# A change to a kernel

A Trainium2 kernel in Tile. Each change is traced through the code before it is run; then its result is given, and at the end why.

## The inputs

From the reference program:

~~~python
D_MODEL = 1024
BATCH = 1
SEQ = 512
DEPTH = 2
CTX_LEN = 256
GRID_W = 64
BLOCK_Q = 128
ROPE_THETA = 10000.0
EPS = 1e-6
GROUP_W = D_MODEL // 4
D_MIX = 4 * GROUP_W
POOL_WINDOWS = (2, 4, 8, 16)
POOL_GC = GROUP_W // len(POOL_WINDOWS)
GQA_HEADS = 4
GQA_KV_HEADS = 2
GQA_HD = GROUP_W // GQA_HEADS
HY_ORDER = 2
HY_C = GROUP_W
HY_BANDS = 8
HY_EMB = 1 + 2 * HY_BANDS
HY_FW = 64
HY_DIRS = 2
HY_DECAY_TARGET = 1e-2
HY_FAST_PCT = 0.3
HY_SLOW_PCT = 1.5
MLA_HEADS = 4
MLA_Q_RANK = D_MODEL // 4
MLA_KV_RANK = D_MODEL // 8
MLA_NOPE = GROUP_W // MLA_HEADS
MLA_ROPE = MLA_NOPE // 2
MLA_V = GROUP_W // MLA_HEADS
N_EXPERTS = 16
EC_CAPACITY = 2
EXPERT_FF = D_MODEL // 2
COL_SIZES = (GQA_KV_HEADS * GQA_HD, GQA_KV_HEADS * GQA_HD, MLA_KV_RANK, MLA_ROPE,
             GQA_HEADS * GQA_HD, MLA_Q_RANK, GROUP_W, (HY_ORDER + 1) * HY_C)
COL_SPLITS = tuple(sum(COL_SIZES[:i + 1]) for i in range(len(COL_SIZES) - 1))
IN_COLS = sum(COL_SIZES)
~~~

The reference program's inputs, by name, type and shape:

~~~text
x: float32 [1, 512, 1024]
c: float32 [1, 1024]
ctx: float32 [1, 256, 1024]
c_ctx: float32 [1024]
norm1_g: float32 [2, 1024]
norm2_g: float32 [2, 1024]
w_mod: float32 [2, 1024, 6144]
b_mod: float32 [2, 6144]
w_in: float32 [2, 1024, 1952]
w_out: float32 [2, 1024, 1024]
pool_w: float32 [2, 4, 64, 64]
pool_scale: float32 [2, 256]
gqa_qnorm_g: float32 [2, 64]
gqa_knorm_g: float32 [2, 64]
hy_conv_w: float32 [2, 3, 768]
hy_conv_b: float32 [2, 768]
hy_f_w1: float32 [2, 17, 64]
hy_f_b1: float32 [2, 64]
hy_f_w2: float32 [2, 64, 64]
hy_f_b2: float32 [2, 64]
hy_f_w3: float32 [2, 64, 1024]
hy_freq: float32 [2, 64]
hy_bias: float32 [2, 2, 256]
mla_cq_g: float32 [2, 256]
mla_w_uq: float32 [2, 256, 384]
mla_ckv_g: float32 [2, 128]
mla_w_ukv: float32 [2, 128, 512]
mla_qnorm_g: float32 [2, 96]
mla_knorm_g: float32 [2, 96]
router_w: float32 [2, 1024, 16]
exp_w_gate: float32 [2, 16, 1024, 512]
exp_w_up: float32 [2, 16, 1024, 512]
exp_w_down: float32 [2, 16, 512, 1024]
~~~

## The kernel

This version passes the check below. Parts that the changes do not touch are left out, as marked.

~~~python
import math
from contextlib import ExitStack
from itertools import chain
import numpy as np
import concourse.bass as bass
import concourse.tile as tile
from concourse import mybir
F32 = mybir.dt.float32
F32R = mybir.dt.float32r
U32 = mybir.dt.uint32
AF = mybir.ActivationFunctionType
OP = mybir.AluOpType
AX = mybir.AxisListType
D = 1024
SEQ = 512
CTX = 256
NT = SEQ + CTX
DEPTH = 2
EPS = 1e-6
N_EXP = 16
GRID_W = 64
GROUPS = [[(128, 256), (0, 128)], [(416, 672)], [(256, 416)], [(672, 928)], [(928, 1184)],
          [(1184, 1440)], [(1440, 1696)], [(1696, 1952)]]
GW = [sum(b - a for a, b in g) for g in GROUPS]
PADW = 816
def blocks_(a):
    k, n = a.shape
    return np.ascontiguousarray(a.reshape(k // 128, 128, n).transpose(1, 0, 2).reshape(128, -1)).astype(np.float32)
# ... lines 29 to 35 left out
    sel16 = (p[:, None] % 32 == np.arange(16)[None, :]).astype(f32)
# ... lines 37 to 39 left out
    def rope(width):
        m = width // 4
        inv = 10000.0 ** (-np.arange(m) / m)
        c, s = np.zeros((SEQ, width)), np.zeros((SEQ, width))
        for h in range(2):
            ang = (pos[h].astype(f32)[:, None] * inv.astype(f32)[None, :]).astype(f32).astype(np.float64)
            o = h * width // 2
            c[:, o:o + m], c[:, o + m:o + 2 * m] = np.cos(ang), np.cos(ang)
            s[:, o:o + m], s[:, o + m:o + 2 * m] = -np.sin(ang), np.sin(ang)
        return [a.reshape(4, 128, width).transpose(1, 0, 2).reshape(128, -1) for a in (c, s)]
# ... lines 50 to 89 left out
SMALL = dict(b_mod=48, norm1_g=8, norm2_g=8, pool_scale=2, conv_w=18, conv_b=6, hy_bias=4, cq_g=2, ckv_g=1)
SMALLW = dict(router=128, pool_w=256, w_uq=768, w_ukv=512)
def offsets(d):
    o, r = 0, {}
    for k, n in d.items():
        r[k] = (o, o + n)
        o += n
    return r, o
SO, SN = offsets(SMALL)
WO, WN = offsets(SMALLW)
# ... lines 100 to 104 left out
    def cols(v):
        return np.asarray(v).reshape(-1, 128).T
# ... lines 107 to 109 left out
    def kblocks(w):
        n = w.shape[-1]
        return np.ascontiguousarray(w.reshape(w.shape[0], 8, 128, n).transpose(0, 2, 1, 3)).reshape(w.shape[0], 128, 8 * n)
# ... lines 113 to 149 left out
    def __init__(self):
        self.active = []
    def add(self, gen):
        self.active.append(gen)
    def tick(self, n=1):
        for _ in range(n):
            for g in list(self.active):
                if next(g, self) is self:
                    self.active.remove(g)
    def drain(self):
        while self.active:
            self.tick()
class Block:
    RING = 3
    FLIGHT = 3
    def __init__(self, ctx, tc, I, out, dbg=None):
        self.ctx, self.tc, self.nc, self.I, self.out = ctx, tc, tc.nc, I, out
        self.dbg = dbg or {}
        nc = self.nc
        enter = ctx.enter_context
        self.const = enter(tc.tile_pool(name="const", bufs=1))
        self.work = enter(tc.tile_pool(name="work", bufs=2))
        self.ring = enter(tc.tile_pool(name="ring", bufs=self.RING))
        self.ps = enter(tc.tile_pool(name="ps", bufs=1, space=bass.MemoryType.PSUM))
        self.dram = enter(tc.tile_pool(name="dram", bufs=1, space=bass.MemoryType.DRAM))
        self.run()
    def pool(self, name, bufs=1, side=None):
        kw = {"side": side} if side else {}
        return self.tc.tile_pool(name=name, bufs=bufs, reuse_waits="tile", **kw)
    def ps1(self):
        return self.ps.tile([128, 512], F32, name="b1", tag="b1", bufs=4)
    def ps2(self):
        return self.ps.tile([128, 1024], F32, name="b2", tag="b2", bufs=2)
    def dump(self, key, ap, where=None):
        if key in self.dbg:
            o = self.dbg[key]
            self.nc.sync.dma_start(o if where is None else o[where], ap)
    def load(self, src, width=2048):
        t = self.ring.tile([128, 2048], F32, name="ringt", tag="ringt")
        self.nc.sync.dma_start(t[:, :width], src)
        return t
    def run(self):
        nc, I = self.nc, self.I
        c = self.const
        self.cst = c.tile([128, I["cst"].shape[1]], F32, name="cst")
# ... lines 195 to 197 left out
        self.sel16 = self.cst[:, 130:146]
# ... lines 199 to 209 left out
        self.ones = c.tile([128, 128], F32, name="ones")
        nc.vector.memset(self.ones, 1.0)
        self.eps = c.tile([128, 1], F32, name="eps")
        nc.vector.memset(self.eps, EPS)
        self.invn = c.tile([128, 9], F32, name="invn")
# ... lines 215 to 219 left out
        self.xs = [d.tile([n, D], F32, name=f"xs{i}") for i, n in enumerate((SEQ, CTX))]
        self.xh = [d.tile([n, D], F32, name=f"xh{i}") for i, n in enumerate((SEQ, CTX))]
        self.spec = {(l, s): d.tile([2, 128, 2 if s == "l" else 1, 2, 2, 256], F32, name=f"spec{l}{s}")
                     for l in range(2) for s in ("l", "c") if (l, s) != (1, "c")}
        self.sqn = {k: c.tile([128, 4], F32, name=f"sqn{k[0]}{k[1]}") for k in self.spec}
        self.mrow = [d.tile([48, 2, 128], F32, name=f"mrow{l}") for l in range(2)]
        cT = c.tile([128, 8, 2], F32, name="cT")
        nc.sync.dma_start(cT, I["cT"].rearrange("p (k s) -> p k s", s=2))
        self.scT = c.tile([128, 8, 32], F32, name="scT")
# ... lines 229 to 244 left out
    def load_small(self, l):
        nc, I, c = self.nc, self.I, self.const
        self.small[l] = c.tile([128, SN], F32, name="small", tag="small", bufs=2)
        nc.gpsimd.dma_start(self.small[l], I["small"][l])
    def sm(self, l, k):
        a, b = SO[k]
        return self.small[l][:, a:b]
    def modulation(self, l):
# ... lines 253 to 255 left out
        mod = self.const.tile([128, 96], F32, name="modT", tag="modT", bufs=2)
        self.modT[l] = mod
        bm = self.sm(l, "b_mod")
        for j in range(12):
# ... lines 260 to 266 left out
            part = self.work.tile([128, 512], F32, name="part", tag="part")
# ... lines 268 to 279 left out
        row = self.work.tile([96, 128], F32, name="mrow", tag="mrow", bufs=1)
# ... lines 281 to 283 left out
    def mod_cols(self, l, seg, s):
        return self.modT[l].rearrange("p (g k s) -> p g k s", g=6, s=2)[:, seg, :, s]
    def scale_shift(self, l, which):
        nc = self.nc
        A = self.const.tile([128, 2, 8], F32, name=f"A{which}", tag=f"A{which}", bufs=2)
        B = self.const.tile([128, 2, 8], F32, name=f"B{which}", tag=f"B{which}", bufs=2)
        g = self.sm(l, f"norm{which}_g")
        base = 3 * (which - 1)
        for s in range(2):
            nc.vector.scalar_tensor_tensor(A[:, s], self.mod_cols(l, base + 1, s), 1.0, g, op0=OP.add, op1=OP.mult)
            nc.vector.tensor_copy(B[:, s], self.mod_cols(l, base, s))
        return A, B
    def filter_loads(self, p):
        nc, I = self.nc, self.I
        self.feats = p.tile([17, NT], F32, name="feats")
        nc.scalar.dma_start(self.feats, I["feats"])
        self.fw = p.tile([128, 1283], F32, name="fsm")
        nc.scalar.dma_start(self.fw, I["fsm"])
        self.decay = p.tile([128, 6, 256], F32, name="decay")
        nc.scalar.dma_start(self.decay, I["decay"].rearrange("p (b c) -> p b c", c=256))
        self.tabs = {}
        for s, nb, n in (("l", 4, SEQ), ("c", 2, CTX)):
            self.tabs[s] = p.tile([128, 2, 2, nb // 2, n // 2], F32, name="fdft" + s)
            nc.scalar.dma_start(self.tabs[s], I["fdft" + s].rearrange("p (x r b f) -> p x r b f", x=2, r=2, b=nb // 2))
    def filter_mlp(self, p):
        nc, w = self.nc, self.fw
        sc = p.tile([128, 3], F32, name="fsc")
# ... lines 311 to 314 left out
        for st in range(2):
# ... lines 316 to 318 left out
            u = p.tile([128, NT], F32, name="fu", tag="fu")
            nc.scalar.activation(u, pt[:, :NT], AF.Identity, bias=sc[:, st:st + 1], scale=sc[:, 2:3])
            k = p.tile([128, NT], F32, name="fk", tag="fk")
            nc.vector.tensor_scalar(k, u, magic, magic, op0=OP.add, op1=OP.subtract)
            nc.vector.tensor_tensor(u, u, k, op=OP.subtract)
            h = p.tile([128, NT], F32, name="fh", tag="fh", bufs=2)
            nc.scalar.activation(h, u, AF.Sin, scale=6.283184)
            src, K = h, 128
        t = p.tile([128, 512], F32, name="fws", tag="fws")
# ... lines 328 to 333 left out
    def filters(self, p):
        hid, w3, decay, tabs = self.hid, self.w3, self.decay, self.tabs
        for l in range(DEPTH):
            for s, nb, n, o0 in (("l", 4, SEQ, 0), ("c", 2, CTX, 512)):
                if (l, s) not in self.spec:
                    continue
                self.filter_spectrum(p, hid[l][:, o0:o0 + n], w3[l], decay[:, (o0 // 128):(o0 // 128) + nb],
                                     tabs[s], nb, n, self.spec[l, s], self.sqn[l, s])
    def filter_spectrum(self, p, hid, w3, decay, tab, nb, n, spec, sqn):
        nc = self.nc
        EO = p.tile([128, 4, 1024], F32, name="fEO", tag="fEO", bufs=2)
        acc = p.tile([128, 1024], F32, name="facc", tag="facc", bufs=2)
        half = nb // 2
        for b in range(nb):
# ... lines 348 to 355 left out
            if not b:
                z = p.tile([1, 512], F32, name="fz", tag="fz")
# ... lines 358 to 360 left out
            dst = acc if not b else p.tile([128, 1024], F32, name="fs", tag="fs", bufs=1)
# ... lines 362 to 364 left out
        for f in range(half):
            for ri in range(2):
# ... lines 367 to 371 left out
                od = p.tile([128, 512], F32, name="fod", tag="fod", bufs=2)
                nc.scalar.activation(od, pa[:, 512:1024], AF.Copy)
                t = p.tile([128, 2, 2, 256], F32, name="fsp", tag="fsp", bufs=2)
# ... lines 375 to 385 left out
    def layer(self, l, mod, npg, xh):
# ... lines 387 to 392 left out
        self.smw = self.const.tile([128, WN], F32, name="smallw", tag="smallw")
# ... lines 394 to 403 left out
        def alloc(i, ks):
            p = otp[i].__enter__()
            for h in range(2):
                t = p.tile([128, len(ks), wid], F32R, name=f"oT{h}")
                for j, k in enumerate(ks):
                    self.oT[h][k] = t[:, j]
        alloc(0, (0, 1))
        with ExitStack() as rows_stack:
            with self.pool("hT", side="right") as hp:
                hT = [hp.tile([128, 8, NT], F32R, name=f"hT{i}") for i in range(2)]
# ... lines 414 to 416 left out
                G = rows.tile([128, 6, 512], F32, name="rowsG")
                MQ = rows.tile([128, 6, 384], F32, name="rowsMQ")
                MK = rows.tile([128, 6, 384], F32, name="rowsMK")
                MV = rows.tile([128, 6, 256], F32, name="rowsMV")
                self.G, self.MQ, self.MK, self.MV = G, MQ, MK, MV
                self.rsq = rows.tile([128, 6, 12], F32, name="rsq")
                cvg = self.pool("cv")
                cvp = cvg.__enter__()
                self.cv = cvp.tile([128, 6, wid], F32, name="cv")
                hyg = self.pool("hyt")
                hyt = hyg.__enter__().tile([128, 2048], F32, name="dftf")
# ... lines 428 to 439 left out
        with self.pool("ring2") as r2p:
# ... lines 441 to 444 left out
            self.xn = xp.tile([128, nb, D], F32, name="xn")
# ... lines 446 to 455 left out
    def xsrc(self, l):
        return [self.I["xin"][0:SEQ], self.I["xin"][SEQ:NT]] if l == 0 else self.xs
    def gain_tables(self, l):
        nc, c = self.nc, self.const
        gr = c.tile([128, 320], F32, name="gr", tag="gr")
        nc.gpsimd.dma_start(gr, self.I["gains"][l][None, :].to_broadcast([128, 320]))
        self.gr = gr
        self.tG = c.tile([128, 4, 2, 2, 64], F32, name="tG", tag="tG")
        self.tM = c.tile([128, 4, 2, 2, 32], F32, name="tM", tag="tM")
        for tab, rp, go, w in ((self.tG, self.ropeG, (0, 64), 64), (self.tM, self.ropeM, (128 + 64, 224 + 64), 32)):
# ... lines 466 to 474 left out
    def conv_tables(self, l, last):
        nc, c = self.nc, self.const
        self.cw, self.cb, self.hb = {}, {}, {}
        for s in ("l",) if last else ("l", "c"):
            q = self.sqn[l, s]
            rs = c.tile([128, 4], F32, name="rsn" + s, tag="rsn" + s)
            nc.vector.reciprocal(rs, q)
            w = c.tile([128, 3, 6], F32, name="cw" + s, tag="cw" + s)
            b = c.tile([128, 6], F32, name="cb" + s, tag="cb" + s)
            h = c.tile([128, 2, 2], F32, name="hb" + s, tag="hb" + s)
# ... lines 485 to 492 left out
    def split(self, hi, lo, src, eng="act"):
        nc = self.nc
        if eng == "act":
            nc.scalar.activation(hi, src, AF.Copy)
        else:
            nc.vector.tensor_copy(hi, src)
        nc.vector.tensor_tensor(lo, src, hi.bitcast(F32), op=OP.subtract)
    def rstd(self, out, ss, n):
        nc = self.nc
        nc.scalar.activation(out, ss, AF.Sqrt, bias=self.eps, scale=1.0 / n)
        nc.vector.reciprocal(out, out)
    def norm_load(self, l, p):
        nc = self.nc
        out = []
        for s, nb in ((0, 4), (1, 2)):
            for b in range(nb):
                x = p.tile([128, D], F32, name="xrow", tag="xrow", bufs=6)
                nc.gpsimd.dma_start(x, self.xsrc(l)[s][128 * b:128 * b + 128])
                j = p.tile([128, D], F32, name="junk", tag="junk", bufs=1)
                ss = self.work.tile([128, 1], F32, name="ss", tag="ss", bufs=4)
                nc.scalar.activation(j, x, AF.Square, accum_out=ss)
                r = self.work.tile([128, 1], F32, name="rs", tag="rs", bufs=4)
                self.rstd(r, ss, D)
                d = p.tile([128, 128], F32, name="diag", tag="diag", bufs=6)
# ... lines 517 to 520 left out
    def norm1(self, l, hT, xh, A1, B1):
        nc, p = self.nc, self.npool
        for s, b0, nb in ((0, 0, 4), (1, 4, 2)):
            o = 128 * b0
            w = 128 * nb
            for k in range(8):
# ... lines 527 to 533 left out
                h32 = p.tile([128, 512], F32, name="h32", tag="h32", bufs=3)
                nc.vector.tensor_scalar(h32[:, :w], pt[:, :w], a, b, op0=OP.mult, op1=OP.add)
                (nc.gpsimd if k % 2 else nc.vector).tensor_tensor(lo, h32[:, :w], hi.bitcast(F32), op=OP.subtract)
    def project_in(self, l, hT, last, side):
# ... lines 538 to 540 left out
        wp, rp = wpg.__enter__(), rpg.__enter__()
        def split_group(g):
            w = self.load(self.I[f"win{g}"][l], 8 * GW[g])
            n = GW[g]
            hi, lo = [], []
            for k in range(8):
                a = wp.tile([128, 256], F32R, name="whi", tag="whi", bufs=8)
                b = wp.tile([128, 256], F32R, name="wlo", tag="wlo", bufs=8)
                self.split(a[:, :n], b[:, :n], w[:, n * k:n * k + n])
                hi.append(a[:, :n])
                lo.append(b[:, :n])
            return hi, lo
        def tok_major(hi, lo, b, n):
            pt = self.ps1()
            t = slice(128 * b, 128 * b + 128)
            for k in range(8):
                nc.tensor.matmul(pt[:, :n], hT[0][:, k, t], hi[k], start=k == 0, stop=False)
                nc.tensor.matmul(pt[:, :n], hT[0][:, k, t], lo[k], start=False, stop=False)
                nc.tensor.matmul(pt[:, :n], hT[1][:, k, t], hi[k], start=False, stop=k == 7)
            return pt
        def col_major(hi, lo, c, ctx):
            pt = self.ps2()
            cs = slice(128 * c, 128 * c + 128)
            for k in range(8):
                for w, h, first, end in ((hi, 0, True, False), (lo, 0, False, False), (hi, 1, False, True)):
                    for a, b in ((0, 512), (512, 768)) if ctx else ((0, 512),):
                        nc.tensor.matmul(pt[:, a:b], w[k][:, cs], hT[h][:, k, a:b],
                                         start=first and k == 0, stop=end and k == 7)
            return pt
        blocks = list(range(6))
        qblocks = list(range(4)) if last else blocks
        pipe = Pipe()
        order = [2, 3, 0, 1]
        w = {order[0]: split_group(order[0])}
        for x, g in enumerate(order):
            hi, lo = w.pop(g)
            todo = qblocks if g == 3 else blocks
            for b in todo:
# ... lines 579 to 583 left out
                else:
                    pt = tok_major(hi, lo, b, n)
                    if g == 2 or g == 3:
                        raw = rp.tile([128, 256], F32, name="raw", tag="raw", bufs=3)
# ... lines 588 to 600 left out
        up = self.up = upg.__enter__().tile([128, 2, PADW], F32, name="up")
# ... lines 602 to 627 left out
    def rope_add(self, p, dst, src, tab, b, heads, m, tag):
        nc = self.nc
        w = 4 * m
        C = tab[0][:, None, :].to_broadcast([128, heads, w])
        t = p.tile([128, heads, w], F32, name="rt" + tag, tag="rt" + tag, bufs=2)
# ... lines 633 to 641 left out
    def gqa_rows(self, l, p, b, has_q):
# ... lines 643 to 645 left out
        X = self.G[:, b, 128:512].rearrange("p (h d) -> p h d", d=64)
        sq = p.tile([128, 6, 64], F32, name="sqg", tag="sqg", bufs=1)
        nc.scalar.activation(sq[:, :nh], X[:, :nh], AF.Square)
        rs = self.rsq[:, b, 0:nh]
        nc.vector.tensor_reduce(rs, sq[:, :nh], axis=AX.X, op=OP.add)
        self.rstd(rs, rs, 64)
        K = X[:, 0:2]
        nc.vector.tensor_tensor(K, K, rs[:, 0:2][:, :, None].to_broadcast([128, 2, 64]), op=OP.mult)
        for i, (h0, h1) in enumerate(((0, 2), (2, 6))):
            if i and not has_q:
                continue
            Y = X[:, h0:h1]
# ... lines 658 to 664 left out
    def low_rank(self, l, p, raw, parts, gain, n):
        nc = self.nc
        st = self.work.tile([128, 2], F32, name="mst", tag="mst", bufs=4)
        jk = p.tile([128, 256], F32, name="mjk", tag="mjk", bufs=1)
# ... lines 669 to 671 left out
        rr = self.work.tile([128, 1], F32, name="mrr", tag="mrr", bufs=4)
        self.rstd(rr, st[:, 0:1], n)
        yield
        pt = self.ps1()
# ... lines 676 to 678 left out
        xT = p.tile([128, 2, 128], F32, name="mxT", tag="mxT", bufs=2)
# ... lines 680 to 683 left out
    def mla_k_rows(self, l, p, b, raw):
        nc = self.nc
        st, rr, xT = yield from self.low_rank(l, p, raw, ((0, 128), (128, 160)), self.sm(l, "ckv_g"), 128)
# ... lines 687 to 689 left out
        K = self.MK[:, b].rearrange("p (h d) -> p h d", h=4)
# ... lines 691 to 693 left out
        sq = p.tile([128, 4, 96], F32, name="sqm", tag="sqm", bufs=1)
        nc.scalar.activation(sq[:, :, 0:64], K[:, :, 0:64], AF.Square)
        rk = self.work.tile([128, 4], F32, name="mrk", tag="mrk", bufs=2)
# ... lines 697 to 702 left out
        kr = p.tile([128, 1, 32], F32, name="mkr", tag="mkr", bufs=2)
# ... lines 704 to 710 left out
    def mla_q_rows(self, l, p, b, raw):
        nc = self.nc
        st, rr, xT = yield from self.low_rank(l, p, raw, ((0, 256),), self.sm(l, "cq_g"), 256)
# ... lines 714 to 717 left out
        Q = self.MQ[:, b].rearrange("p (h d) -> p h d", h=4)
        nc.scalar.activation(self.MQ[:, b], pq[:, :384], AF.Copy, scale=rr)
        sq = p.tile([128, 4, 96], F32, name="sqm", tag="sqm", bufs=1)
        nc.scalar.activation(sq, Q, AF.Square)
        rs = self.rsq[:, b, 6:10]
        nc.vector.tensor_reduce(rs, sq, axis=AX.X, op=OP.add)
# ... lines 724 to 754 left out
        def step(new=None):
            queue.insert(0, new)
            for g in queue:
                if g is not None:
                    next(g, None)
            del queue[2:]
            side.tick()
# ... lines 762 to 770 left out
    def attend(self, p, kind, pair, i, ks, qs):
# ... lines 772 to 774 left out
        P = {h: self.probs(p, kind, qs[h], ks[h], i, kb, self.rsq[:, i, (2 if kind == "g" else 6) + h:][:, 0:1])
# ... lines 776 to 788 left out
    def t_raw(self, srcs, w):
        pt = self.ps1()
        for i, s in enumerate(srcs):
            self.nc.tensor.transpose(pt[:w, 128 * i:128 * i + 128], s, self.ident)
        return pt
    def t_pair(self, p, srcs, mode):
        tag, n = ("qop", 1) if mode == "stack" else ("kop", 2)
        out = [[p.tile([128, NT], F32R, name=tag, tag=tag, bufs=8 if tag == "kop" else 7) for _ in range(n)] for h in range(2)]
# ... lines 797 to 811 left out
    def t_in(self, p, srcs, tag):
        out = [p.tile([128, NT], F32R, name=tag, tag=tag, bufs=8 if tag == "kop" else 7) for _ in range(2)]
        for x in range(0, len(srcs), 3):
            part = srcs[x:x + 3]
            pt = self.t_raw(part, 96)
            c = slice(128 * x, 128 * x + 128 * len(part))
            self.split(out[0][:96, c], out[1][:96, c], pt[:96, :128 * len(part)])
            yield
        return out
    def probs(self, p, kind, q, k, i, kb, scale):
        nc = self.nc
        k0, n = 128 * kb[0], 128 * len(kb)
        S = self.ps2()
        c = slice(128 * i, 128 * i + 128)
        K = 128 if kind == "g" else 96
# ... lines 827 to 831 left out
        nm = self.work.tile([128, 1], F32, name="nm", tag="nm", bufs=6)
        nc.vector.tensor_reduce(nm, S[:, :n], axis=AX.X, op=OP.max, negate=True)
        nc.vector.tensor_tensor(nm, nm, scale, op=OP.mult)
        P = p.tile([128, NT], F32, name="P", tag="P", bufs=4)
        sm = self.work.tile([128, 1], F32, name="sm", tag="sm", bufs=6)
# ... lines 837 to 843 left out
    def probs_t(self, p, P, nk):
        nc = self.nc
        PT = p.tile([128, 6, 128], F32, name="PT", tag="PT", bufs=4)
# ... lines 847 to 857 left out
    def hyena(self, l, p, fwd, last, side):
        nc = self.nc
        chains = []
        for s, nb, n, o0 in (("l", 2, SEQ, 0), ("c", 1, CTX, 512)):
# ... lines 862 to 865 left out
            for d in range(2):
                t = fwd
                if d or nb == 1:
                    t = p.tile([128, 4 * nb * m], F32, name=f"dft{s}{d}", tag=f"dft{s}{d}")
# ... lines 870 to 873 left out
        pipe = Pipe()
# ... lines 875 to 880 left out
    def hyena_both(self, halves):
        for a in halves:
            yield from self.hyena_chain(*a)
    def hyena_chain(self, p, l, s, nb, n, o0, c, tab):
# ... lines 885 to 888 left out
        T = lambda name, shape, bufs=1: p.tile(shape, F32, name=name + k, tag=name + k, bufs=bufs)
        src = self.cv[:, c, o0:o0 + n]
        for o in range(2):
            F = T("F", [128, nb, 2, 2, 128])
            nc.sync.dma_start(F.rearrange("p f r t c -> p (f r t) c"),
                              self.spec[l, s][o, :, :, :, :, 128 * c:128 * c + 128].rearrange("p f r t c -> p (f r t) c"))
            A, B = F[:, :, 0], F[:, :, 1]
# ... lines 896 to 911 left out
            od = T("za", [128, nb, 2, 128], 2)
            nc.scalar.activation(od, pz[:, :, :, 1], AF.Copy)
            Z = T("Z", [128, 2, nb, 2, 128])
            for r in range(2):
# ... lines 916 to 918 left out
            Y = T("Y", [128, 2, nb, 2, 128])
            Q = T("Q", [128, 2, nb, 2, 128])
            nc.gpsimd.tensor_tensor(Q[:, 0], Zs, B, op=OP.mult)
            nc.vector.tensor_tensor(Y[:, 0], Zr, A, op=OP.mult)
            nc.gpsimd.tensor_tensor(Q[:, 1], Zs, A, op=OP.mult)
            nc.vector.tensor_tensor(Y[:, 1], Zr, B, op=OP.mult)
            nc.vector.tensor_tensor(Y[:, 0], Y[:, 0], Q[:, 0], op=OP.subtract)
            nc.vector.tensor_tensor(Y[:, 1], Y[:, 1], Q[:, 1], op=OP.add)
            U = T("Z", [128, nb, 2, 2, 128])
# ... lines 928 to 931 left out
            yield
            py = self.ps1()[:, :2 * m].rearrange("p (x t) -> p x t", x=2)
            for x in range(2):
                for f in range(nb):
# ... lines 936 to 947 left out
    def multipool(self, l, p, last):
        nc = self.nc
        u = self.up
        W = PADW
        add = lambda o, a, b: nc.gpsimd.tensor_tensor(o, a, b, op=OP.add)
        pw = self.smw[:, WO["pool_w"][0]:WO["pool_w"][1]].rearrange("p (c e) -> p c e", c=2)
        sc = self.sm(l, "pool_scale")
        for c in range(2):
            F = p.tile([128, W], F32, name="pF", tag="pF")
            T = p.tile([128, W], F32, name="pT", tag="pT")
            nc.gpsimd.memset(F, 0.0)
            lo, hi = slice(0, 64), slice(64, 128)
            if c == 0:
# ... lines 961 to 963 left out
            else:
                T2 = p.tile([128, W], F32, name="pT2", tag="pT2")
# ... lines 966 to 970 left out
            for e, o in enumerate((16, 520, 544, 792)):
                nc.gpsimd.tensor_tensor(F[:, o:o + 8], F[:, o:o + 8], self.edges[:, c, e], op=OP.mult)
            nc.vector.scalar_tensor_tensor(F, F, self.winv[:, c:c + 1], u[:, c], op0=OP.mult, op1=OP.subtract)
            yield
            pt = self.ps2()
            w = 512 if last else 768
            nc.tensor.matmul(pt[:, 0:512], pw[:, c], F[:, 16:528], start=True, stop=True)
            if not last:
                nc.tensor.matmul(pt[:, 512:768], pw[:, c], F[:, 544:800], start=True, stop=True)
            hi_, lo_ = self.oT[0][c][:, :w], self.oT[1][c][:, :w]
            nc.scalar.activation(hi_, pt[:, :w], AF.Copy, scale=sc[:, c:c + 1])
            nc.vector.scalar_tensor_tensor(lo_, pt[:, :w], sc[:, c:c + 1], hi_.bitcast(F32), op0=OP.mult, op1=OP.subtract)
    def project_out(self, l, wp, rp, xsrc, last, A2, B2):
        nc = self.nc
        oT = self.oT
        nb = 4 if last else 6
# ... lines 987 to 989 left out
        for s in range(1 if last else 2):
            t = wp.tile([128, 8, 128], F32, name=f"gB{s}")
            nc.sync.dma_start(t, self.mrow[l][16:24, s, :][None].to_broadcast([128, 8, 128]))
            gB.append(t.rearrange("p k d -> p (k d)"))
            for b in range(4) if not s else range(2):
                nc.sync.dma_start(self.xn[:, 4 * s + b], xsrc[s][128 * b:128 * b + 128])
        streams = [0] if last else [1, 0]
        R = {s: self.route_tables(rp, s, A2, B2) for s in streams}
        self.ss = rp.tile([128, nb, 4], F32, name="ss2")
        self.rs2 = rp.tile([128, nb], F32, name="rs2")
        pipe = Pipe()
        sel = {}
        for g in range(4):
            w = ws[g]
            if g < 2:
                ws.append(load(g + 2))
            hi, lo = [], []
            for k in range(8):
                a = wp.tile([128, 256], F32R, name="whi", tag="whi", bufs=12)
                b = wp.tile([128, 256], F32R, name="wlo", tag="wlo", bufs=12)
                self.split(a, b, w[:, 256 * k:256 * k + 256])
                hi.append(a)
                lo.append(b)
            cs = slice(256 * g, 256 * g + 256)
            for s in streams:
                for b in range(4 * s, 4 if not s else 6):
                    t = slice(128 * b, 128 * b + 128)
                    pt = self.ps1()
                    for k in range(8):
                        nc.tensor.matmul(pt[:, :256], oT[0][k][:, t], hi[k], start=k == 0, stop=False)
                        nc.tensor.matmul(pt[:, :256], oT[0][k][:, t], lo[k], start=False, stop=False)
                        nc.tensor.matmul(pt[:, :256], oT[1][k][:, t], hi[k], start=False, stop=k == 7)
                    m = wp.tile([128, 256], F32, name="mixed", tag="mixed", bufs=3)
                    nc.vector.tensor_tensor(m, pt[:, :256], gB[s][:, cs], op=OP.mult)
                    nc.vector.tensor_tensor(self.xn[:, b, cs], self.xn[:, b, cs], m, op=OP.add)
                    pipe.add(self.route_part(l, rp, s, b, g, R[s]["xT"]))
                    pipe.tick()
                pipe.add(self.route_logits(rp, s, g, R[s]))
                if g == 3:
                    pipe.add(self.route_stream(l, rp, s, R[s], sel))
        pipe.drain()
        return [sel[s] for s in sorted(streams)]
    def route_tables(self, p, s, A2, B2):
        nc = self.nc
        wr = self.smw[:, 0:128].rearrange("p (k e) -> p k e", k=8)
        wa = p.tile([128, 8, 16], F32, name=f"wa{s}")
        nc.gpsimd.tensor_tensor(wa, wr, A2[:, s][:, :, None].to_broadcast([128, 8, 16]), op=OP.mult)
        pb = self.ps1()
        for k in range(8):
            nc.tensor.matmul(pb[:, :16], B2[:, s, k:k + 1].to_broadcast([128, 128]), wr[:, k], start=k == 0, stop=k == 7)
        rb = p.tile([128, 16], F32, name=f"rb{s}")
        nc.vector.tensor_copy(rb, pb[:, :16])
        lg = p.tile([128, 2, 2, 16], F32, name=f"lg{s}")
        return dict(wa=wa, rb=rb, lg=lg, xT=[])
    def route_part(self, l, p, s, b, g, xT):
        nc = self.nc
        x = self.xn[:, b, 256 * g:256 * g + 256]
        j = p.tile([128, 256], F32, name="sqj", tag="sqj", bufs=1)
        nc.scalar.activation(j, x, AF.Square, accum_out=self.ss[:, b, g:g + 1])
        if g == 3:
            dst = self.xs[s] if l < DEPTH - 1 else self.out
            i = b - 4 * s
            nc.scalar.dma_start(dst[128 * i:128 * i + 128], self.xn[:, b])
        yield
        pt = self.ps1()
        for k in range(2):
            nc.tensor.transpose(pt[:, 128 * k:128 * k + 128], x[:, 128 * k:128 * k + 128], self.ident)
        t = p.tile([128, 256], F32, name="xT", tag="xT", bufs=8)
        if b % 2:
            nc.vector.tensor_copy(t, pt[:, :256])
        else:
            nc.scalar.activation(t, pt[:, :256], AF.Copy)
        xT.append(t)
        if g == 3:
            i = b - 4 * s
            rs = self.rs2[:, b:b + 1]
            nc.vector.tensor_reduce(rs, self.ss[:, b], axis=AX.X, op=OP.add)
            self.rstd(rs, rs, D)
            yield
            xh = p.tile([128, D], F32, name="xh", tag="xh", bufs=3)
            nc.vector.tensor_scalar(xh, self.xn[:, b], rs, None, op0=OP.mult)
            nc.sync.dma_start(self.xh[s][128 * i:128 * i + 128], xh)
    def route_logits(self, p, s, g, R):
        nc = self.nc
        nb = 2 if s else 4
        yield
        yield
        pl = self.ps1()
        for i in range(nb):
            t = R["xT"].pop(0)
            for k in range(2):
                nc.tensor.matmul(pl[:, 16 * i:16 * i + 16], t[:, 128 * k:128 * k + 128], R["wa"][:, 2 * g + k],
                                 start=k == 0, stop=k == 1)
        lg = R["lg"][:, :nb // 2].rearrange("p j h e -> p h j e")
        v = pl[:, :16 * nb].rearrange("p (h j e) -> p h j e", h=2, e=16)
        if not g:
            nc.vector.tensor_copy(lg, v)
        else:
            nc.vector.tensor_tensor(lg, lg, v, op=OP.add)
    def route_stream(self, l, p, s, R, sel):
        nc = self.nc
        nb = 2 if s else 4
        rs = self.rs2[:, 4 * s:4 * s + nb]
        yield
        yield
        yield
        if not s:
            e = self.work.tile([128, 1], F32, name="expw", tag="expw", bufs=1)
            nc.scalar.activation(e, self.eps, AF.Exp)
        lg = R["lg"][:, :nb // 2]
        nc.vector.tensor_tensor(lg, lg, rs.rearrange("p (h j) -> p j h", h=2)[:, :, :, None].to_broadcast([128, nb // 2, 2, 16]),
                                op=OP.mult)
        nc.vector.tensor_tensor(lg, lg, R["rb"][:, None, None, :].to_broadcast([128, nb // 2, 2, 16]), op=OP.add)
        sel[s] = yield from self.route(l, p, s, R["lg"])
    def route(self, l, p, s, lg):
        nc = self.nc
        nj, cap = (2, 64) if s == 0 else (1, 32)
        rep, n = 128 // cap, 128 * nj
        L = lg[:, :nj]
        if s in (0, 1):
            for h in range(2):
                for j in range(nj):
                    self.dump(f"lg{l}{s}", L[:, j, h], (slice(None), nj * h + j))
        mx = p.tile([128, 2, 2], F32, name="mx", tag="mx", bufs=2)[:, :nj]
        bc = mx[:, :, :, None].to_broadcast([128, nj, 2, 16])
        nc.vector.tensor_reduce(mx, L, axis=AX.X, op=OP.max)
        nc.vector.tensor_tensor(L, L, bc, op=OP.subtract)
        nc.scalar.activation(L, L, AF.Exp)
        nc.vector.tensor_reduce(mx, L, axis=AX.X, op=OP.add)
        nc.vector.reciprocal(mx, mx)
        nc.vector.tensor_tensor(L, L, bc, op=OP.mult)
        yield
        pa = self.ps1()
        for j in range(nj):
            nc.tensor.transpose(pa[:32, 128 * j:128 * j + 128], L[:, j].rearrange("p h e -> p (h e)"), self.ident)
        W = [p.tile([32, 256], F32, name=f"tk{i}", tag=f"tk{i}", bufs=2)[:, :n] for i in range(2)]
        nc.vector.tensor_copy(W[0], pa[:32, :n])
        vals = p.tile([32, 128], F32, name="vals", tag="vals", bufs=2)
        idx = p.tile([32, 64], U32, name="idx", tag="idx", bufs=2)
        idf = p.tile([32, 128], F32, name="idf", tag="idf", bufs=2)
# ... lines 1130 to 1136 left out
        nc.vector.tensor_copy(vals[:, cap:].rearrange("e (r c) -> e r c", c=cap),
                              vals[:, None, :cap].to_broadcast([32, rep - 1, cap]))
        nc.vector.tensor_copy(idf.rearrange("e (r c) -> e r c", c=cap), idx[:, None, :cap].to_broadcast([32, rep, cap]))
        nc.vector.tensor_scalar(idf, idf, self.half[:32, s:s + 1], None, op0=OP.add)
        yield
        yield
        pv = self.ps1()
        nc.tensor.transpose(pv[:, 0:32], vals, self.ident[:32, :32])
        nc.tensor.transpose(pv[:, 32:64], idf, self.ident[:32, :32])
        tv = p.tile([128, 2, 2, 16], F32, name="tv", tag="tv", bufs=2)
        nc.vector.tensor_copy(tv.rearrange("p a h e -> p (a h e)"), pv[:, 0:64])
        yield
        pf = self.ps1()
        for a in range(2):
            nc.tensor.matmul(pf[:, 16 * a:16 * a + 16], self.flip[s], tv[:cap, a, 1], start=True, stop=True)
        ti = self.const.tile([128, 2, 16], F32, name=f"ti{s}", tag=f"ti{s}", bufs=1)
        m = p.tile([128, 16], F32, name="mm", tag="mm", bufs=2)
        nc.vector.tensor_tensor(m, tv[:, 0, 0], pf[:, 0:16], op=OP.is_ge)
        nc.vector.tensor_tensor(ti[:, 0], tv[:, 0, 0], pf[:, 0:16], op=OP.max)
        d = p.tile([128, 16], F32, name="md", tag="md", bufs=2)
# ... lines 1157 to 1159 left out
        gidx = self.const.tile([128, 8], U32, name=f"gidx{s}", tag=f"gidx{s}", bufs=1)
# ... lines 1161 to 1163 left out
        sidx = self.const.tile([128, 16], U32, name=f"sidx{s}", tag=f"sidx{s}", bufs=1)
        nc.vector.tensor_scalar(sidx, ti[:, 1], float(rep), self.off[:, s:s + 1], op0=OP.mult, op1=OP.add)
        return dict(gate=ti[:, 0], sidx=sidx, gidx=gidx, cap=cap, rep=rep, s=s)
    def moe(self, l, p, sel, A2, B2, last, rings):
        nc, tc = self.nc, self.tc
# ... lines 1169 to 1171 left out
        I = self.I
# ... lines 1173 to 1175 left out
        W = {}
        ahead = iter(enumerate(chunks))
        flight = []
        def load(n):
            for _ in range(n):
                i, (key, src) = next(ahead, (0, (None, None)))
                if key is not None:
                    rp, tag, bufs = slots[i % len(slots)]
                    W[key] = rp.tile([128, 2048], F32, name=tag, tag=tag, bufs=bufs)
                    d = nc.sync.dma_start(W[key], src)
                    if len(flight) >= self.FLIGHT:
                        tc.add_manual_dep(d.ins, flight[-self.FLIGHT], mybir.DependencyInfo(
                            mybir.DependencyClass.Sync, mybir.DependencyReason.DATA), reason="few loads in flight")
                    flight.append(d.ins.name)
        load(len(slots))
        G2 = p.tile([128, 4, 128], F32, name="G2")
        for q in range(2):
            nc.gpsimd.dma_start(G2[64 * q:64 * q + 64], self.mrow[l][40 + 4 * q:44 + 4 * q, 0][None].to_broadcast([64, 4, 128]))
        if not last:
            G2c = p.tile([128, 2, 128], F32, name="G2c")
            for q in range(4):
                nc.gpsimd.dma_start(G2c[32 * q:32 * q + 32],
                                  self.mrow[l][40 + 2 * q:42 + 2 * q, 1][None].to_broadcast([32, 2, 128]))
        def gather(S, g):
            s = S["s"]
            raw = p.tile([128, D], F32, name=f"graw{s}", tag=f"graw{s}", bufs=2)
            nc.gpsimd.indirect_dma_start(out=raw, out_offset=None, in_=self.xh[s],
                                         in_offset=bass.IndirectOffsetOnAxis(ap=S["gidx"][:, g:g + 1], axis=0))
            pt = self.ps2()
            for k in range(8):
                nc.tensor.transpose(pt[:, 128 * k:128 * k + 128], raw[:, 128 * k:128 * k + 128], self.ident)
            t = p.tile([128, 8, 128], F32, name=f"xg{s}", tag=f"xg{s}", bufs=2)
            for k in range(8):
                src = pt[:, 128 * k:128 * k + 128]
                if k % 2:
                    nc.vector.tensor_scalar(t[:, k], src, A2[:, s, k:k + 1], B2[:, s, k:k + 1], op0=OP.mult, op1=OP.add)
                else:
                    nc.scalar.activation(t[:, k], src, AF.Identity, bias=B2[:, s, k:k + 1], scale=A2[:, s, k:k + 1])
            xg[s, g] = t
        def scatter(S, e, py, n, gain, dst):
            y = p.tile([128, n], F32, name=f"y{S['s']}", tag=f"y{S['s']}", bufs=6)
            nc.vector.scalar_tensor_tensor(y, py[:, :n], S["gate"][:, e:e + 1], gain.rearrange("p k d -> p (k d)"),
                                           op0=OP.mult, op1=OP.mult)
            nc.gpsimd.indirect_dma_start(
                out=dst.rearrange("t (h d) -> (t h) d", h=D // n),
                out_offset=bass.IndirectOffsetOnAxis(ap=S["sidx"][:, e:e + 1], axis=0), in_=y, in_offset=None,
                compute_op=OP.add)
        def glu(pa, n, tag):
            sg = p.tile([64, 512], F32, name="sg", tag="sg", bufs=2)
            nc.scalar.activation(sg[:, :n], pa[0:64, :n], AF.Silu)
            h = p.tile([64, n], F32, name="h" + tag, tag="h" + tag, bufs=2)
            nc.vector.tensor_tensor(h, pa[64:128, :n], sg[:, :n], op=OP.mult)
            return h
        def expert(e):
            wg, wu, wd = [[W.pop((e, m, i)) for i in range(2)] for m in "gud"]
            X = xg[0, e // 2]
            o = 64 * (e % 2)
            pa = self.ps1()
            for k in range(8):
                if last and k == 4:
                    yield
                c = slice(512 * (k % 4), 512 * (k % 4) + 512)
                for j, (w, h) in enumerate(((wg, 0), (wg, 1), (wu, 0), (wu, 1))):
                    nc.tensor.matmul(pa[32 * j:32 * j + 32], X[:, k, o + 32 * h:o + 32 * h + 32], w[k // 4][:, c],
                                     start=k == 0, stop=k == 7, tile_position=(0, 32 * j))
            h = glu(pa, 512, "l")
            if not last:
                yield
                Xc = xg[1, e // 4]
# ... lines 1245 to 1264 left out
            hT = p.tile([128, nh, 64], F32, name="hTm", tag="hTm", bufs=2)
# ... lines 1266 to 1294 left out
def body(tc, I, out, dbg=None):
    with ExitStack() as ctx:
        Block(ctx, tc, I, out, dbg)
def kernel(**inputs):
    import concourse.bacc as bacc
    from concourse.bass_utils import run_bass_kernel_spmd
    arrays = layout(inputs)
    nc = bacc.Bacc("TRN2", target_bir_lowering=False, num_devices=1)
    I = {k: nc.dram_tensor(k, v.shape, mybir.dt.from_np(v.dtype), kind="ExternalInput").ap() for k, v in arrays.items()}
    out = nc.dram_tensor("out_0_dram", (SEQ, D), F32, kind="ExternalOutput").ap()
    with tile.TileContext(nc, schedule_with_timeline_sim=True) as tc:
        body(tc, I, out)
    r = run_bass_kernel_spmd(nc, [arrays], core_ids=[0])
    return r.results[0]["out_0_dram"].reshape(1, SEQ, D)
~~~

## The check

Each version is built for the chip and then run in the instruction-level simulator with its race detector on. The run must end, and the outputs must be finite and agree with the reference within bounds. A version can fail by a data race, a semaphore race, a deadlock, NaN or inf, wrong values, a read of memory that it has not written, or a refusal by the build. The simulator fills memory that was never written with NaN and refuses most reads of bytes that still belong to an earlier tile. Tile gives a tile its slot at its first write; tiles of one tag take their slots in the order in which the code first writes them, while other ready work may be reordered; a deadlock over slots is found when the kernel is built.

## Change 1, to the kernel above

~~~diff
--- before.py
+++ after.py
@@ -1022,70 +1022,85 @@
                     m = wp.tile([128, 256], F32, name="mixed", tag="mixed", bufs=3)
                     nc.vector.tensor_tensor(m, pt[:, :256], gB[s][:, cs], op=OP.mult)
                     nc.vector.tensor_tensor(self.xn[:, b, cs], self.xn[:, b, cs], m, op=OP.add)
-                    pipe.add(self.route_part(l, rp, s, b, g, R[s]["xT"]))
+                    pipe.add(self.route_part(l, rp, s, b, g, R[s]))
                     pipe.tick()
-                pipe.add(self.route_logits(rp, s, g, R[s]))
-                if g == 3:
+                if g < 3:
+                    pipe.add(self.route_logits(rp, s, g, R[s]))
+                else:
                     pipe.add(self.route_stream(l, rp, s, R[s], sel))
         pipe.drain()
         return [sel[s] for s in sorted(streams)]
     def route_tables(self, p, s, A2, B2):
         nc = self.nc
         wr = self.smw[:, 0:128].rearrange("p (k e) -> p k e", k=8)
-        wa = p.tile([128, 8, 16], F32, name=f"wa{s}")
-        nc.gpsimd.tensor_tensor(wa, wr, A2[:, s][:, :, None].to_broadcast([128, 8, 16]), op=OP.mult)
+        wa = p.tile([128, 8, 32], F32, name=f"wa{s}")
+        nc.gpsimd.memset(wa, 0.0)
+        nc.gpsimd.tensor_tensor(wa[:, :, 0:16], wr, A2[:, s][:, :, None].to_broadcast([128, 8, 16]), op=OP.mult)
         pb = self.ps1()
         for k in range(8):
             nc.tensor.matmul(pb[:, :16], B2[:, s, k:k + 1].to_broadcast([128, 128]), wr[:, k], start=k == 0, stop=k == 7)
         rb = p.tile([128, 16], F32, name=f"rb{s}")
         nc.vector.tensor_copy(rb, pb[:, :16])
         lg = p.tile([128, 2, 2, 16], F32, name=f"lg{s}")
-        return dict(wa=wa, rb=rb, lg=lg, xT=[])
-    def route_part(self, l, p, s, b, g, xT):
-        nc = self.nc
+        return dict(wa=wa, rb=rb, lg=lg)
+    def route_part(self, l, p, s, b, g, R):
+        nc = self.nc
+        i = b - 4 * s
         x = self.xn[:, b, 256 * g:256 * g + 256]
         j = p.tile([128, 256], F32, name="sqj", tag="sqj", bufs=1)
         nc.scalar.activation(j, x, AF.Square, accum_out=self.ss[:, b, g:g + 1])
         if g == 3:
             dst = self.xs[s] if l < DEPTH - 1 else self.out
-            i = b - 4 * s
             nc.scalar.dma_start(dst[128 * i:128 * i + 128], self.xn[:, b])
         yield
         pt = self.ps1()
         for k in range(2):
             nc.tensor.transpose(pt[:, 128 * k:128 * k + 128], x[:, 128 * k:128 * k + 128], self.ident)
-        t = p.tile([128, 256], F32, name="xT", tag="xT", bufs=8)
+        if not i:
+            R["xT"] = p.tile([128, 2, 256 if s else 512], F32, name=f"xT{s}", tag=f"xT{s}", bufs=2)
+        t = R["xT"][:, :, 128 * i:128 * i + 128]
+        v = pt[:, :256].rearrange("p (k t) -> p k t", k=2)
         if b % 2:
-            nc.vector.tensor_copy(t, pt[:, :256])
+            nc.vector.tensor_copy(t, v)
         else:
-            nc.scalar.activation(t, pt[:, :256], AF.Copy)
-        xT.append(t)
-        if g == 3:
-            i = b - 4 * s
-            rs = self.rs2[:, b:b + 1]
-            nc.vector.tensor_reduce(rs, self.ss[:, b], axis=AX.X, op=OP.add)
-            self.rstd(rs, rs, D)
-            yield
-            xh = p.tile([128, D], F32, name="xh", tag="xh", bufs=3)
-            nc.vector.tensor_scalar(xh, self.xn[:, b], rs, None, op0=OP.mult)
-            nc.sync.dma_start(self.xh[s][128 * i:128 * i + 128], xh)
+            nc.scalar.activation(t, v, AF.Copy)
+        if g < 3:
+            return
+        rs = self.rs2[:, b:b + 1]
+        nc.vector.tensor_reduce(rs, self.ss[:, b], axis=AX.X, op=OP.add)
+        self.rstd(rs, rs, D)
+        yield
+        pl = self.ps1()
+        for k in range(2):
+            nc.tensor.matmul(pl[:, 0:16], t[:, k], R["wa"][:, 6 + k, 0:16], start=k == 0, stop=k == 1)
+        h, j = (i // 2, i % 2) if not s else (i, 0)
+        nc.vector.tensor_tensor(R["lg"][:, j, h], R["lg"][:, j, h], pl[:, 0:16], op=OP.add)
+        xh = p.tile([128, D], F32, name="xh", tag="xh", bufs=2)
+        nc.vector.tensor_scalar(xh, self.xn[:, b], rs, None, op0=OP.mult)
+        nc.sync.dma_start(self.xh[s][128 * i:128 * i + 128], xh)
     def route_logits(self, p, s, g, R):
         nc = self.nc
         nb = 2 if s else 4
-        yield
-        yield
-        pl = self.ps1()
+        n = 128 * nb
+        yield
+        yield
+        if not g:
+            R["pl"] = self.ps2()
+        for k in range(2):
+            c = 2 * g + k
+            j = c % 4
+            nc.tensor.matmul(R["pl"][32 * j:32 * j + 32, :n], R["wa"][:, c], R["xT"][:, k], start=c < 4, stop=c in (2, 3, 4, 5),
+                             tile_position=(0, 32 * j))
+        if g < 2:
+            return
+        part = p.tile([128, 512], F32, name="lpart", tag="lpart", bufs=1)[:, :n]
+        nc.scalar.activation(part, R["pl"][:, :n], AF.Copy)
+        yield
+        pg = self.ps1()
         for i in range(nb):
-            t = R["xT"].pop(0)
-            for k in range(2):
-                nc.tensor.matmul(pl[:, 16 * i:16 * i + 16], t[:, 128 * k:128 * k + 128], R["wa"][:, 2 * g + k],
-                                 start=k == 0, stop=k == 1)
-        lg = R["lg"][:, :nb // 2].rearrange("p j h e -> p h j e")
-        v = pl[:, :16 * nb].rearrange("p (h j e) -> p h j e", h=2, e=16)
-        if not g:
-            nc.vector.tensor_copy(lg, v)
-        else:
-            nc.vector.tensor_tensor(lg, lg, v, op=OP.add)
+            nc.tensor.matmul(pg[:, 16 * i:16 * i + 16], part[:, 128 * i:128 * i + 128], self.sel16, start=True, stop=True)
+        nc.vector.tensor_copy(R["lg"][:, :nb // 2].rearrange("p j h e -> p h j e"),
+                              pg[:, :16 * nb].rearrange("p (h j e) -> p h j e", h=2, e=16))
     def route_stream(self, l, p, s, R, sel):
         nc = self.nc
         nb = 2 if s else 4
@@ -1122,7 +1137,7 @@
         pa = self.ps1()
         for j in range(nj):
             nc.tensor.transpose(pa[:32, 128 * j:128 * j + 128], L[:, j].rearrange("p h e -> p (h e)"), self.ident)
-        W = [p.tile([32, 256], F32, name=f"tk{i}", tag=f"tk{i}", bufs=2)[:, :n] for i in range(2)]
+        W = [p.tile([32, 256], F32, name=f"tk{i}", tag=f"tk{i}", bufs=1)[:, :n] for i in range(2)]
         nc.vector.tensor_copy(W[0], pa[:32, :n])
         vals = p.tile([32, 128], F32, name="vals", tag="vals", bufs=2)
         idx = p.tile([32, 64], U32, name="idx", tag="idx", bufs=2)
~~~

### Trace

1. The diff, hunk by hunk.
 - `project_out`: `route_part` gets the dict `R[s]`, not a list; `route_logits` is added only for g < 3, `route_stream` only for g == 3.
 - `route_tables`: `wa` becomes [128, 8, 32], memset to 0, columns 0:16 written; the dict loses `xT`.
 - `route_part`: one tile per group and stream, tag `xT{s}`, bufs=2, stored in `R["xT"]` at i == 0; blocks write column slices. For g == 3 there are two direct matmuls and an add into `R["lg"]`; `xh` goes from 3 bufs to 2.
 - `route_logits`: a `ps2` tile `R["pl"]` held over g = 0..2, column-tiled matmuls, a copy to `lpart`, a fold by `sel16`, a copy into `lg`.
 - `route`: tags `tk0`, `tk1` go to bufs=1.

2. Is `wa` fully written and legal? The memset covers all 32 columns, and the gpsimd product rewrites 0:16, with both operands in SBUF. The two writes touch the same bytes on Pool, and Tile tracks that overlap. Columns 16:32 stay 0. Closed.

3. Do the column tiles accumulate correctly? c = 2g + k and j = c % 4. The trips are g=0: c=0 (j 0, start), c=1 (j 1, start); g=1: c=2 (j 2, start and stop), c=3 (j 3, the same); g=2: c=4 (j 0, no start, stop), c=5 (j 1, the same). The output is `[32*j:32*j+32, :n]`, with n = 512 or 256 fp32, at most 2048 bytes, one bank. The Trainium skill's PSUM page states that `first_mm` clears a bank times the quadrants written, so the starts of j=1, 2, 3 leave quadrant 0 alone, and c=4 adds onto c=0. All matmuls use row position 0 with K=128, so no different row tiles meet in the bank. Closed.

4. Does the fold give logits? `part` is [128, n] with rows 32j+e. `sel16` is 1 where p % 32 == e, so `part^T @ sel16` sums the four quadrants. Rows 32j+16..31 hold 0 from step 2 and meet zero weights. Each of the nb products has its own 16 columns with start=True, and none accumulates with another. For s=0, block i = 2h+j; for s=1, i = h, j = 0; both match the direct `h, j` in `route_part`. The arithmetic is right, given the proper `xT`.

5. Do the PSUM slots suffice? `b2` has 2 bufs. In layer 0 each stream holds one from g=0 to g=2, and the printed lines of `project_out` and the routing code take no other `ps2`. `gather` takes it afterwards. No slot cycle appears here.

6. Space: `xT` goes from 8 × 1024 = 8192 bytes to 2 × 4096 + 2 × 2048 = 12288; `xh` drops 4096; `lpart` adds 2048; `tk` drops 2048; `wa` adds 512 per stream. The growth is about 1 KiB or less in layer 0. The total cannot be formed from the printed lines.

7. Does `route_logits` still find its own `xT`? The old list kept tiles in order with `pop(0)`; now `R["xT"]` is one name, rebound at i == 0. With two streams (layer 0), let P be parts and L logits. After s=0, b=3 of group g, L0 is added. Next group, b=4: P3 step 2, L0 step 1. b=5: L0 step 2. s=0 b=0: L0 step 3 issues the matmuls; P0' does only step 1. b=1: P0' step 2 rebinds `R["xT"]`, after L0 read it. For s=1, L1 reaches step 3 at s=0 b=2, and the next P4' step 2 is in the next group. Both streams are safe.

8. The same with `streams = [0] if last else [1, 0]`, the last layer. At g=0, b=3 the tick runs P2 step 2 and P3 step 1; then L0 is added, active = [P3, L0].
 - g=1, b=0: P3 step 2 writes columns 384:512 of the group-0 tile; L0 reaches its first `yield`; P0' does its square.
 - g=1, b=1: active [L0, P0', P1']. L0 reaches its second `yield`. P0' step 2 runs `if not i: R["xT"] = p.tile(...)`, then writes columns 0:128 of the new tile.
 - g=1, b=2: active [L0, P1', P2']. L0 step 3 comes first and issues `R["wa"][:, c], R["xT"][:, k]` over 512 columns.
 `R["xT"]` is now the group-1 tile, in which only columns 0:128 of each k are written. P1' writes 128:256 after L0 in this same tick, P2' and P3' later still.

9. Could ordering by Tile repair that read? Dependencies follow the accesses in code order. The writes of columns 128:512 are traced after the read, so they are made to wait for it, not the reverse. The tile took its slot at P0's write of 0:128 and has no earlier write to 128:512. Those bytes are either never written or left by an earlier tile of that memory. Even the one written block is group 1's data under group 0's weights. This is followed to a failure: a read of bytes this tile never wrote.

10. Does `lg` have a similar order problem? In layer 0, L0(2) step 4 copies `lg` at s=0 b=1 of g=3, and P0(3) step 3 adds at b=2, which is fine; s=1 is earlier still. In the last layer, L0(2) step 3 is at g=3 b=2 and step 4 at b=3, but P0(3) step 3 adds into `R["lg"]` at b=2. That reads `lg` before any write, and the copy at b=3 then drops the addend. This is a second fault, met after the one at g=1.

11. `tk` with bufs=1: each stream takes tk0 and tk1 once. The later stream's first write must wait for the earlier one's readers, which are on lines 1130 to 1136, left out. The printed steps put stream 1 well ahead, and nothing more can be said. `route_stream` needs all rs values: for s=0 during the drain, P3 reaches step 3 in the second tick and route_stream uses `rs2` in the fourth, so that closes.

12. Weighing: layer 0 traces clean in PSUM, tiling and rebinding. In the last layer the two-yield delay of `route_logits` outlasts the one-tick gap before the next group's block 0 rebinds `R["xT"]`, on every schedule because generator order is fixed in the code. The read of 384 unwritten columns per k at g=1 comes first, the unwritten `lg` read later. NaN or wrong values would be consequences. The forecast is a read of unwritten or another tile's memory.

Verdict before the run: it reads memory that it has not written, or goes out of bounds (chance of passing: 3 in 100).

### Result

The version read memory that it had not written, or went out of bounds.

~~~text
RuntimeError: Attempt to read data for sbuf tensor xT0_12252 (id: 1701) accessed memory that's potentially conflicting with
  - kop_10736 (line 796, 
~~~

## Trying a fix

Steps 8 and 9 found it: `xT0_12252` is the rebound stream-0 tile, and its unwritten bytes still belong to `kop_10736` from line 796; the message is cut there. Removing one `yield` before `R["pl"]` runs the readers before the rebinding, and also mends step 10's `lg` order.

~~~diff
--- before.py
+++ after.py
@@ -1084,5 +1084,4 @@
         n = 128 * nb
         yield
-        yield
         if not g:
             R["pl"] = self.ps2()
~~~

In the last layer the matmuls now run at b=1, ahead of block 0's rebinding in that tick; the `lg` copy runs at g=3, b=2, ahead of block 0's addition. Block 3's transpose still precedes both. Buffers and space totals stay the same. Both orders rest on the pipe's list order, which is fixed. What remains is the never-completed numerical check and the `tk` reuse on left-out lines. Chance of passing: 88 in 100.

The patched version passed the check.

The patched version passes, so build, memory, races and values hold in the simulator; it was not run on a chip. The patch cures the fault, and by the code step 10's `lg` order too, which no run tested alone. It gives up one tick between the last block's transposes and the group's matmuls. Keeping one `xT` per group would mend the rebinding as well, but not `lg`.

## Why change 1 failed

A name looked up after a `yield` gives the tile bound at that moment, and `Pipe.tick` runs generators in the order added; both rules come from the code. Before the change, `xT.append(t)` and `pop(0)` over a tag of 8 buffers handed each group its own tiles at this two-yield delay, and `lg` was written by `route_logits` alone, in group order, until `route_stream`. By the code a chip would be harmed too: group 0's weights would multiply group 1's block 0 and stale bytes, spoiling the routing logits (not run).

The trace in hindsight. The forecast before the run was right, and by the true cause; steps 8 and 9 decided it and hold. The result settles step 9's "either never written or left by an earlier tile": an earlier tile had left them. Step 10's second fault recounts correctly, but the first run did not reach it. In the patched version the copy into `lg` comes at block 2, ahead of block 0's addition in the same tick. Step 6 left the space total open, and step 11 left open the `tk` readers on left-out lines. The pass answers both for the build and the simulator.

To carry over. When a change replaces a queue of tiles with one name shared by delayed generators, count ticks from the producer's last write to the reader and to the next rebind, separately for each stream count, because a dropped stream shortens that gap.
